# A change to a kernel

A Trainium2 kernel in Tile. Each change is traced through the code before it is run; then its result is given, and at the end why.

## The inputs

From the reference program:

~~~python
D_MODEL = 1024
BATCH = 1
SEQ = 1024
DEPTH = 1
DEC_BATCH = 8
DEC_SEQ = 16
PAST_LEN = 512
CHUNK = 64
EPS = 1e-6
SSD_HEADS = 16
SSD_HEAD_DIM = 64
D_SSM = SSD_HEADS * SSD_HEAD_DIM
SSD_GROUPS = 2
D_STATE = 128
CONV_W = 4
D_CONV = D_SSM + 2 * SSD_GROUPS * D_STATE
FOX_HEADS = 8
FOX_HEAD_DIM = 64
D_FOX = FOX_HEADS * FOX_HEAD_DIM
Q_BLOCK = 128
D_MIX = D_SSM + D_FOX
SPLIT_SIZES = (D_SSM, D_CONV, SSD_HEADS, D_FOX, D_FOX, D_FOX, FOX_HEADS)
D_IN_PROJ = sum(SPLIT_SIZES)
D_FF = 4 * D_MODEL
kernel_name = "hybrid_ssd_fox_streaming_step"
_first_inputs = setup_inputs
_narrow_inputs = setup_inputs
~~~

The reference program's inputs, by name, type and shape:

~~~text
x_prompt: float32 [1, 1024, 1024]
x_sample: float32 [8, 16, 1024]
cache_k: float32 [1, 8, 512, 8, 64]
cache_v: float32 [1, 8, 512, 8, 64]
cache_logf: float32 [1, 8, 512, 8]
state_ssm: float32 [1, 8, 16, 64, 128]
state_conv: float32 [1, 8, 3, 1536]
norm1_w: float32 [1, 1024]
w_in: float32 [1, 1024, 4120]
conv_w: float32 [1, 4, 1536]
conv_b: float32 [1, 1536]
dt_bias: float32 [1, 16]
A_log: float32 [1, 16]
D_skip: float32 [1, 16]
ssd_norm_w: float32 [1, 1024]
f_bias: float32 [1, 8]
q_norm_w: float32 [1, 64]
k_norm_w: float32 [1, 64]
w_out: float32 [1, 1536, 1024]
norm2_w: float32 [1, 1024]
w_up: float32 [1, 1024, 4096]
w_down: float32 [1, 4096, 1024]
~~~

## The kernel

This version passes the check below. Parts that the changes do not touch are left out, as marked.

~~~python
from contextlib import contextmanager
import concourse.bass as bass
import concourse.tile as tile
from concourse import mybir
F32 = mybir.dt.float32
F32R = mybir.dt.float32r
I32 = mybir.dt.int32
AF = mybir.ActivationFunctionType
ALU = mybir.AluOpType
AX = mybir.AxisListType
PSUM = bass.MemoryType.PSUM
DRAM = bass.MemoryType.DRAM
P = 128
D_MODEL = 1024
SEQ = 1024
NB = 8
TS = 16
PAST = 512
T = SEQ + NB * TS
NT = T // P
NTP = SEQ // P
TB = 384
NTB = T // TB
KD = D_MODEL // P
HS = 16
HF = 8
DF = 4096
EPS = 1e-6
NEG = -1e30
class Trunk:
    def __init__(self, nc, tc, I, O):
        self.nc, self.tc, self.I, self.O = nc, tc, I, O
        self.n = 0
    def pool(self, name, bufs=1, side="left", space=None):
        kw = dict(name=name, bufs=bufs, reuse_waits="tile")
        if space is not None:
            kw["space"] = space
        else:
            kw["side"] = side
        g = self.tc.tile_pool(**kw)
        return g
    def t(self, pool, shape, dt, tag, bufs=None):
        self.n += 1
        kw = {} if bufs is None else {"bufs": bufs}
        return pool.tile(shape, dt, tag=tag, name=f"{tag}_{self.n}", **kw)
    @contextmanager
    def later(self, by=1000000):
        self.tc.cur_priority += by
        try:
            yield
        finally:
            self.tc.cur_priority -= by
    def rsqrt(self, pool, v, out, n):
        nc = self.nc
        ti = self.t(pool, [P, n], I32, "rs_i")
# ... lines 56 to 61 left out
        for it in range(3):
            nc.vector.tensor_tensor(a, y, y, op=ALU.mult)
            nc.vector.tensor_tensor(a, a, xh, op=ALU.mult)
            nc.vector.scalar_tensor_tensor(out if it == 2 else y, a, 1.5, y, op0=ALU.add, op1=ALU.mult)
    def split(self, src, n, raw_pool, pool, tag, bufs, lo="v"):
        nc = self.nc
        raw = self.t(raw_pool, [P, n], F32, "wraw")
        nc.sync.dma_start(raw, src)
        w = self.t(pool, [P, 2, n], F32R, tag, bufs)
        nc.scalar.activation(w[:, 0, :], raw, AF.Copy)
        eng = nc.vector if lo == "v" else nc.gpsimd
        eng.tensor_tensor(w[:, 1, :], raw, w[:, 0, :].bitcast(F32), op=ALU.subtract)
        return w
    def mm(self, out, lhsT, rhs, start, stop):
        self.nc.tensor.matmul(out, lhsT, rhs, start=start, stop=stop)
    def consts(self):
        nc, I = self.nc, self.I
        p = self.cp0
# ... lines 80 to 101 left out
        nc.sync.dma_start(self.w1, I["n1w"])
    def load_x(self, tb, pr):
        nc, I = self.nc, self.I
        xh = self.t(self.xp, [P, 2, KD, TB], F32R, f"xh{tb}")
# ... lines 106 to 130 left out
        with self.later():
            self.bcast_tok(pr, r, self.r1b[:, tb * TB:(tb + 1) * TB])
    def bcast_tok(self, pool, r, out):
        nc = self.nc
        ps = self.t(self.ps, [P, 512], F32, "t")
        for j in range(3):
            dg = self.t(pool, [P, P], F32, "diag", 2)
            nc.vector.tensor_scalar(dg, self.c["ident"], r[:, j:j + 1], None, op0=ALU.mult)
            self.mm(ps[:, j * P:(j + 1) * P], self.c["ones"], dg, True, True)
        nc.scalar.activation(out, ps[:, :TB], AF.Copy)
    def qkv(self):
        nc, I, O, c = self.nc, self.I, self.O, self.c
        dp = self.dp
# ... lines 144 to 146 left out
        with self.pool("wq", 6, "right") as wp, self.pool("wqr", 3, "right") as wr, \
# ... lines 148 to 152 left out
            for g in range(4):
# ... lines 154 to 198 left out
                for i in range(NT):
# ... lines 200 to 203 left out
                    if i % 4 == 3:
                        half, i0 = i // 4, i - 3
                        for w in range(2):
# ... lines 207 to 209 left out
                            if w == 0:
# ... lines 211 to 214 left out
                                for h in range(2):
                                    for e in range(2):
                                        nc.sync.dma_start(
                                            self.Qd[g][i0:i0 + 4, 64 * e:64 * e + 64, h, :, :].rearrange("i p l t -> p i (l t)"),
                                            st[64 * h:64 * h + 64].rearrange("p i l t -> p i (l t)").bitcast(F32))
                            else:
                                st = self.t(p2, [P, 2, 512], F32R, "kst")
                                nc.scalar.activation(st[:, 0, :], ps, AF.Copy)
                                nc.vector.tensor_tensor(st[:, 1, :], ps, st[:, 0, :].bitcast(F32), op=ALU.subtract)
                                for h in range(2):
                                    for e in range(2):
                                        nc.sync.dma_start(self.KSd[g][h, 64 * e:64 * e + 64, half * 512:(half + 1) * 512],
                                                          st[64 * h:64 * h + 64, e, :].bitcast(F32))
                nc.sync.dma_start(O["kx"][:, :, sl].rearrange("i p d -> p i d"), qkv[:, :, 128:256])
                ps = self.t(self.ps, [P, 512], F32, "t")
                nc.tensor.transpose(ps[:, 0:P], qkv[:, NT - 1, 0:P], c["ident"])
                nc.tensor.transpose(ps[:, P:2 * P], qkv[:, NT - 1, P:2 * P], c["ident"])
                nc.vector.tensor_copy(self.qTs[:, g, :], ps[:, 0:P])
                nc.vector.tensor_copy(self.kTs[:, g, :], ps[:, P:2 * P])
                nc.scalar.activation(self.vs[:, g, :], qkv[:, NT - 1, 256:384], AF.Copy)
    def gates(self):
        nc, I, O, c = self.nc, self.I, self.O, self.c
        with self.pool("g1", 1) as p:
            N = NT * 24
            fl = lambda a: a.rearrange("p a b -> p (a b)")
            y = self.dtf
            nc.vector.tensor_tensor(y, y, self.bias24.unsqueeze(1).to_broadcast([P, NT, 24]), op=ALU.add)
            e = self.t(p, [P, N], F32, "e")
            z = self.t(p, [P, N], F32, "z")
            z2 = self.t(p, [P, N], F32, "z2")
            q = self.t(p, [P, N], F32, "q")
            yf = fl(y)
            nc.vector.tensor_scalar(e, yf, -1.0, None, op0=ALU.mult)
            nc.vector.tensor_tensor(e, e, yf, op=ALU.min)
            nc.scalar.activation(e, e, AF.Exp)
            nc.vector.tensor_scalar(z, e, 2.0, None, op0=ALU.add)
            nc.vector.reciprocal(z, z)
            nc.vector.tensor_tensor(z, z, e, op=ALU.mult)
            nc.vector.tensor_tensor(z2, z, z, op=ALU.mult)
            nc.vector.tensor_scalar(q, z2, 1.0 / 19, None, op0=ALU.mult)
            for m in (17, 15, 13, 11, 9, 7, 5, 3):
                nc.vector.scalar_tensor_tensor(q, q, 1.0 / m, z2, op0=ALU.add, op1=ALU.mult)
            nc.vector.tensor_scalar(z, z, 2.0, None, op0=ALU.mult)
            nc.vector.scalar_tensor_tensor(q, q, 1.0, z, op0=ALU.add, op1=ALU.mult)
            q3 = q.rearrange("p (a b) -> p a b", b=24)
            nc.vector.scalar_tensor_tensor(self.dt, y[:, :, 0:16], 0.0, q3[:, :, 0:16], op0=ALU.max, op1=ALU.add)
            nc.vector.scalar_tensor_tensor(self.lf, y[:, :, 16:24], 0.0, q3[:, :, 16:24], op0=ALU.min, op1=ALU.subtract)
            nc.gpsimd.dma_start(O["lf"], self.lf)
    def scans(self):
        nc, I, c = self.nc, self.I, self.c
        cp, dp = self.cp, self.dp
        with self.pool("sc1", 1) as p:
            al = self.t(p, [P, HS], F32, "al")
            nc.sync.dma_start(al, I["alog"].partition_broadcast(P))
            nc.scalar.activation(al, al, AF.Exp)
            dA = self.t(p, [P, NT, HS], F32, "dA")
            nc.vector.scalar_tensor_tensor(dA, self.dt, -1.0, al.unsqueeze(1).to_broadcast([P, NT, HS]),
                                           op0=ALU.mult, op1=ALU.mult)
            dAs = self.t(p, [P, NB, HS], F32, "dAs")
# ... lines 274 to 277 left out
            fl = lambda a: a.rearrange("p a b -> p (a b)")
            self.mm(ps[:, 0:128], c["tri"], fl(dA[:, 0:NTP, :]), True, True)
            self.mm(ps[:, 128:144], c["btri"], dA[:, NTP, :], True, True)
            self.mm(ps[:, 144:272], c["ones"], fl(dA[:, 0:NTP, :]), True, True)
            self.mm(ps[:, 272:288], c["bon"], dA[:, NTP, :], True, True)
            self.mm(ps[:, 288:416], c["ones"], fl(dAs), True, True)
            acs = self.acs
            tot = self.t(p, [P, 272], F32, "tot")
            nc.vector.tensor_copy(fl(acs), ps[:, 0:144])
            nc.vector.tensor_scalar(fl(self.nacs), fl(acs), -1.0, None, op0=ALU.mult)
            nc.vector.tensor_copy(tot, ps[:, 144:416])
            nc.vector.tensor_tensor(fl(self.tail), tot[:, 0:144], fl(acs), op=ALU.subtract)
            nc.vector.tensor_scalar(fl(self.tail), fl(self.tail), 0.0, None, op0=ALU.min)
            nc.scalar.activation(fl(self.tail), fl(self.tail), AF.Exp)
            nc.scalar.activation(fl(self.dec), tot[:, 0:128], AF.Exp)
            nc.scalar.activation(fl(self.decs), tot[:, 144:272], AF.Exp)
            self.acsTd = self.t(dp, [NT * HS, P], F32, "acsTd")
            pt = self.t(self.ps, [P, 512], F32, "t")
            nc.tensor.transpose(pt[:, 0:P], fl(acs)[:, 0:128], c["ident"])
# ... lines 297 to 307 left out
            ps = self.t(self.ps, [P, 512], F32, "s")
            self.mm(ps[:, 0:64], c["tri"], fl(lf[:, 0:NTP, :]), True, False)
            self.mm(ps[:, 0:64], c["ones"], fl(pre), False, True)
            self.mm(ps[:, 64:72], c["btri"], lf[:, NTP, :], True, True)
            nc.vector.tensor_copy(fl(self.cF), ps[:, 0:64])
            cn = self.t(p, [P, HF], F32, "cn")
# ... lines 314 to 319 left out
            cT = self.t(p, [P, 3 * P], F32, "cT")
            nc.vector.tensor_scalar(cT[0:64, 0:P], pt[0:64, 0:P], -1.0, None, op0=ALU.mult)
            nc.vector.tensor_copy(cT[0:HF, P:2 * P], pt[0:HF, P:2 * P])
            nc.vector.tensor_scalar(cT[0:HF, 2 * P:3 * P], pt[0:HF, P:2 * P], -1.0, None, op0=ALU.mult)
            nc.sync.dma_start(self.ncTd, cT[0:64, 0:P])
            nc.sync.dma_start(self.cnTd[0], cT[0:HF, P:2 * P])
# ... lines 326 to 332 left out
            ps = self.t(self.ps, [P, 512], F32, "s")
            self.mm(ps[:, 0:256], c["sl"], fl(lc), True, False)
            self.mm(ps[:, 0:256], c["ones"], fl(suf), False, True)
            nk = self.t(p, [P, 4, NB * HF], F32, "nk")
            nc.vector.tensor_copy(fl(nk), ps[:, 0:256])
# ... lines 338 to 343 left out
            nc.sync.dma_start(self.nckTd, nT)
    def dense_in(self, order):
        nc, I, O, c = self.nc, self.I, self.O, self.c
        dp = self.dp
        wp, wr, p = self.wp, self.wr, self.dtmp
        for cb in order:
            ws = [self.split(I["wch"][cb, :, h * 512:(h + 1) * 512], 512, wr, wp, "wc", 4, "vg"[h]) for h in range(2)]
            isz = cb < 8
            if not isz:
# ... lines 353 to 359 left out
            for tb in range(NTB):
                ps = self.t(self.ps, [P, 512], F32, "d")
                xh = self.xh[tb]
                for k in range(KD):
                    w = ws[k // 4]
                    o = (k % 4) * P
                    self.mm(ps[:, :TB], w[:, 0, o:o + P], xh[:, 0, k, :], k == 0, False)
                    self.mm(ps[:, :TB], w[:, 0, o:o + P], xh[:, 1, k, :], False, False)
                    self.mm(ps[:, :TB], w[:, 1, o:o + P], xh[:, 0, k, :], False, k == KD - 1)
                with self.later(-1010000):
                    if isz:
                        nc.vector.tensor_tensor(xr[:, tb * TB:(tb + 1) * TB], ps[:, :TB],
# ... lines 372 to 397 left out
            if isz:
                nc.sync.dma_start(self.zD[cb // 4][:, cb % 4].rearrange("c p t -> p c t"),
                                  th.rearrange("p (c t) -> p c t", t=TB))
                yield 11.7
                continue
            if b < 8:
# ... lines 404 to 406 left out
            nc.sync.dma_start(dst.rearrange("c p t -> p c t"), th.rearrange("p (c t) -> p c t", t=P))
            yield 11.7
    def fox_prompt(self):
        nc, c = self.nc, self.c
        with self.pool("fx", 2) as p:
            for g in range(4):
# ... lines 413 to 422 left out
                for i in range(NTP):
                    W = (i + 1) * P
# ... lines 425 to 430 left out
                    for h in range(2):
                        D = self.t(p, [P, SEQ], F32, "D", 4)
# ... lines 433 to 435 left out
                                                fill=NEG, base=0, channel_multiplier=1)
                        np_ = (W + 511) // 512
                        for a in range(np_):
                            lo, hi = a * 512, min(W, a * 512 + 512)
                            ps = self.t(self.ps, [P, 512], F32, "s")
                            self.mm(ps[:, :hi - lo], q[:, h, 0, :], ks[h][:, lo:hi], True, False)
                            self.mm(ps[:, :hi - lo], q[:, h, 1, :], ks[h][:, lo:hi], False, True)
                            nc.vector.tensor_tensor_reduce(D[:, lo:hi], ps[:, :hi - lo], D[:, lo:hi], 1.0, -3.4e38,
                                                           op0=ALU.add, op1=ALU.max, accum_out=sm[:, 4 * h + a:4 * h + a + 1])
                        nm = sm[:, 4 * h + 2:4 * h + 3]
                        nc.vector.tensor_reduce(nm, sm[:, 4 * h:4 * h + np_], axis=AX.X, op=ALU.max, negate=True)
                        sl = sm[:, 4 * h + 3:4 * h + 4]
                        nc.scalar.activation(D[:, :W], D[:, :W], AF.Exp, bias=nm, accum_out=sl)
                        nc.vector.reciprocal(sl, sl)
                        if h == 0:
                            nc.gpsimd.tensor_scalar(D[:, :W], D[:, :W], sl, 1.0, op0=ALU.mult, op1=ALU.mult)
                        else:
                            nc.scalar.activation(D[:, :W], D[:, :W], AF.Copy, scale=sl)
                        pt = self.t(p, [P, SEQ], F32, "pt", 3)
                        for a in range(np_):
                            lo, hi = a * 512, min(W, a * 512 + 512)
                            ps = self.t(self.ps, [P, 512], F32, "t")
                            for j in range(lo, hi, P):
                                nc.tensor.transpose(ps[:, j - lo:j - lo + P], D[:, j:j + P], c["ident"])
                            if h == 0:
                                nc.scalar.activation(pt[:, lo:hi], ps[:, :hi - lo], AF.Copy)
                            else:
                                nc.vector.tensor_copy(pt[:, lo:hi], ps[:, :hi - lo])
                        pts.append(pt)
                    o = (i % 4) * P
                    for j in range(i + 1):
                        for h in range(2):
                            self.mm(po[64 * h:64 * h + 64, o:o + P], v[:, j, 64 * h:64 * h + 64],
                                    pts[h][:, j * P:(j + 1) * P], j == 0, j == i)
                    if i % 4 == 3:
                        st = self.t(p, [P, 2, 512], F32R, "st", 1)
                        nc.scalar.activation(st[:, 0, :], po, AF.Copy)
                        nc.vector.tensor_tensor(st[:, 1, :], po, st[:, 0, :].bitcast(F32), op=ALU.subtract)
                        nc.sync.dma_start(self.mFd[g][:, :, (i - 3) * P:(i + 1) * P], st.bitcast(F32))
                    yield 0.7 * (i + 1)
    def fox_sample(self):
        nc, I, c = self.nc, self.I, self.c
        with self.pool("fs", 2) as p:
            qb = self.t(p, [P, 4, NB, 32], F32, "qb", 1)
            nc.gpsimd.memset(qb, 0.0)
            q4 = self.qTs.rearrange("p g (b t) -> p g b t", t=TS)
            nc.vector.tensor_copy(qb[0:64, :, :, 0:TS], q4[0:64])
            nc.vector.tensor_copy(qb[64:128, :, :, TS:32], q4[64:128])
            cq = self.t(p, [P, NB], F32, "cq", 1)
            nbn = self.t(p, [P, NB, TS], F32, "nbn", 1)
            mk = self.t(p, [P, TS], F32, "mk", 1)
            mk0 = self.t(p, [TS, TS], F32, "mk0", 1)
            nc.gpsimd.memset(mk0, 0.0)
            nc.gpsimd.affine_select(mk0, mk0, pattern=[[-1, TS]], compare_op=ALU.is_ge, fill=NEG, base=0, channel_multiplier=1)
            mkd = self.t(self.dp, [TS, TS], F32, "mkd")
            nc.sync.dma_start(mkd, mk0)
            for h in range(HF):
                sl = slice(h * TS, (h + 1) * TS)
                nc.sync.dma_start(cq[sl, :], self.cnTd[0, h].rearrange("(b t) -> t b", t=TS))
                nc.sync.dma_start(nbn[sl].rearrange("p b t -> p (b t)"), self.cnTd[1, h].partition_broadcast(TS))
                nc.sync.dma_start(mk[sl, :], mkd)
            psn = self.t(self.ps, [P, 512], F32, "s")
            for b in range(NB):
                for g in range(4):
                    self.mm(psn[32 * g:32 * g + 32, b * TS:(b + 1) * TS], qb[:, g, b, :],
                            self.kTs[:, g, b * TS:(b + 1) * TS], True, True)
            ln = self.t(p, [P, NB, TS], F32, "ln", 1)
            nc.vector.tensor_tensor(nbn, nbn, cq.unsqueeze(2).to_broadcast([P, NB, TS]), op=ALU.add)
            nc.vector.tensor_tensor(nbn, nbn, mk.unsqueeze(1).to_broadcast([P, NB, TS]), op=ALU.add)
            nc.vector.tensor_tensor(ln, nbn, psn[:, 0:P].rearrange("p (b t) -> p b t", t=TS), op=ALU.add)
            oS = self.t(p, [P, 4, P], F32, "oS", 1)
            for b in range(NB):
                kt = self.t(p, [P, 4, PAST], F32, "kt")
                nc.sync.dma_start(kt, I["ckT"][b])
                v = self.t(p, [P, 4, 512], F32, "cv")
                nc.sync.dma_start(v, I["cv"][b])
                D = self.t(p, [P, PAST + P], F32, "D")
                for h in range(HF):
                    nc.sync.dma_start(D[h * TS:(h + 1) * TS, 0:PAST], self.nckTd[b * HF + h].partition_broadcast(TS))
                nc.gpsimd.memset(D[:, PAST:], 0.0)
                ps = self.t(self.ps, [P, 512], F32, "s")
                for g in range(4):
                    self.mm(ps[32 * g:32 * g + 32, :], qb[:, g, b, :], kt[:, g, :], True, True)
                sm = self.t(p, [P, 8], F32, "sm")
                nc.vector.tensor_scalar(D[:, 0:PAST], D[:, 0:PAST], cq[:, b:b + 1], None, op0=ALU.add)
                nc.vector.tensor_tensor_reduce(D[:, 0:PAST], ps, D[:, 0:PAST], 1.0, -3.4e38,
                                               op0=ALU.add, op1=ALU.max, accum_out=sm[:, 0:1])
                nc.vector.tensor_reduce(sm[:, 1:2], ln[:, b, :], axis=AX.X, op=ALU.max)
                nc.vector.tensor_reduce(sm[:, 2:3], sm[:, 0:2], axis=AX.X, op=ALU.max, negate=True)
                nc.scalar.activation(D[:, 0:PAST], D[:, 0:PAST], AF.Exp, bias=sm[:, 2:3], accum_out=sm[:, 3:4])
                dn = D[:, PAST + b * TS:PAST + (b + 1) * TS]
                nc.scalar.activation(dn, ln[:, b, :], AF.Exp, bias=sm[:, 2:3], accum_out=sm[:, 4:5])
                nc.vector.tensor_tensor(sm[:, 5:6], sm[:, 3:4], sm[:, 4:5], op=ALU.add)
                nc.vector.reciprocal(sm[:, 5:6], sm[:, 5:6])
                nc.vector.tensor_scalar(D, D, sm[:, 5:6], None, op0=ALU.mult)
                pt = self.t(p, [P, 5, P], F32, "pt")
                ps = self.t(self.ps, [P, 512], F32, "t")
# ... lines 533 to 549 left out
                nc.vector.tensor_copy(oS[64:128, :, b * TS:(b + 1) * TS], p4[64:128, :, TS:32])
                yield 3.4
            st = self.t(p, [P, 2, 4, P], F32R, "st", 1)
            nc.scalar.activation(st[:, 0], oS, AF.Copy)
            nc.vector.tensor_tensor(st[:, 1], oS, st[:, 0].bitcast(F32), op=ALU.subtract)
            for g in range(4):
                nc.sync.dma_start(self.mFd[g][:, :, SEQ:T], st[:, :, g, :].bitcast(F32))
            yield 0.1
    def ssd(self, g):
        nc, I, O, c = self.nc, self.I, self.O, self.c
        p = self.sp
        acsT = self.acsTd.rearrange("(c h) t -> c h t", h=HS)
        yg = self.yg[g]
        st = None
        for ch in range(NT):
            smp = ch == NTP
# ... lines 566 to 571 left out
            M = self.t(p, [P, 8, P], F32, "M", 2)
            nc.sync.dma_start(M, acsT[ch, 8 * g:8 * g + 8, :].partition_broadcast(P))
            E = self.t(p, [P, 4, P], F32, "E", 2)
# ... lines 575 to 578 left out
            ps = self.t(self.ps, [P, 512], F32, "t")
            self.mm(ps[:, 0:P], bt, ct, True, True)
            nc.tensor.transpose(ps[:, P:2 * P], bt, c["ident"])
            cb = self.t(p, [P, P], F32, "cb", 2)
# ... lines 583 to 594 left out
            for j in range(4):
                nc.tensor.transpose(ps[:, j * P:(j + 1) * P], x[:, j, :], c["ident"])
            xd = self.t(p, [P, 8, 64], F32, "xd", 2)
            nc.vector.tensor_tensor(xd, ps.rearrange("p (h d) -> p h d", d=64),
                                    self.dt[:, ch, 8 * g:8 * g + 8].unsqueeze(2).to_broadcast([P, 8, 64]), op=ALU.mult)
            xt = self.t(p, [P, 8, 64], F32, "xt", 2)
            nc.gpsimd.tensor_tensor(xt, xd, self.tail[:, ch, 8 * g:8 * g + 8].unsqueeze(2).to_broadcast([P, 8, 64]), op=ALU.mult)
            xtf = xt.rearrange("p h d -> p (h d)")
            pd = self.t(self.ps, [P, 512], F32, "o")
            for j in range(4):
                for e in range(2):
                    h = 2 * j + e
                    self.mm(pd[64 * e:64 * e + 64, j * P:(j + 1) * P], xd[:, h, :], M[:, h, :], True, True)
            ygc = yg[:, :, ch * P:(ch + 1) * P]
            pd4 = pd.rearrange("p (a b) -> p a b", b=P)
            if ch > 0:
                po = self.t(self.ps, [P, 512], F32, "s")
                if not smp:
                    for j in range(4):
                        self.mm(po[:, j * P:(j + 1) * P], st[:, j * P:(j + 1) * P], ct, True, True)
                else:
                    for b in range(NB):
                        sb = self.t(p, [P, 512], F32, "sb", 2)
                        nc.sync.dma_start(sb, I["ssT"][b, :, g * 512:(g + 1) * 512])
                        for j in range(4):
                            o = j * P + b * TS
                            self.mm(po[:, o:o + TS], sb[:, j * P:(j + 1) * P], ct[:, b * TS:(b + 1) * TS], True, True)
                        bkb = self.t(p, [P, P], F32, "bkb", 2)
                        nc.vector.tensor_scalar(bkb, bk, c["bon"][:, b * TS:b * TS + 1], None, op0=ALU.mult)
                        pn = self.t(self.ps, [P, 512], F32, "t")
                        self.mm(pn, bkb, xtf, True, True)
                        s8 = sb.rearrange("p (h d) -> p h d", d=64)
                        nc.gpsimd.tensor_tensor(s8, s8, self.decs[:, b, 8 * g:8 * g + 8].unsqueeze(2).to_broadcast([P, 8, 64]), op=ALU.mult)
                        nc.vector.tensor_tensor(sb, pn, sb, op=ALU.add)
                        nc.sync.dma_start(O["sssm"][b, :, g * 512:(g + 1) * 512], sb)
                nc.vector.tensor_tensor(ygc, po.rearrange("p (a b) -> p a b", b=P), E, op=ALU.mult)
                nc.vector.tensor_tensor(ygc, pd4, ygc, op=ALU.add)
            else:
                nc.scalar.activation(ygc, pd4, AF.Copy)
            if not smp:
                pn = self.t(self.ps, [P, 512], F32, "t")
                self.mm(pn, bk, xtf, True, True)
                sn = self.t(p, [P, 512], F32, "st", 2)
                if ch == 0:
                    nc.vector.tensor_copy(sn, pn)
                else:
                    nc.gpsimd.tensor_tensor(sn.rearrange("p (h d) -> p h d", d=64), st.rearrange("p (h d) -> p h d", d=64),
                                            self.dec[:, ch, 8 * g:8 * g + 8].unsqueeze(2).to_broadcast([P, 8, 64]), op=ALU.mult)
                    nc.vector.tensor_tensor(sn, pn, sn, op=ALU.add)
                st = sn
                if ch == NTP - 1:
                    nc.sync.dma_start(O["pssm"][:, g * 512:(g + 1) * 512], st)
            yield 7.0 if not smp else 18.0
    def mix_fox(self):
        nc = self.nc
        mx = self.t(self.mxp, [P, 2, 4, T], F32R, "mx")
        for g in range(4):
            nc.sync.dma_start(mx[:, :, g, :].bitcast(F32), self.mFd[g])
        return mx
    def mix_ssd(self, g):
        nc = self.nc
        p = self.mtp
        mx = self.t(self.mxp, [P, 2, 4, T], F32R, "mx")
        for tb in range(NTB):
            ts = slice(tb * TB, (tb + 1) * TB)
            y = self.yg[g][:, :, ts]
            z = self.t(p, [P, 4, TB], F32, "z", 1)
            nc.sync.dma_start(z, self.zD[g][tb].rearrange("j p t -> p j t"))
            x = self.t(p, [P, 4, TB], F32, "x", 1)
            for j in range(3):
                nc.sync.dma_start(x[:, :, j * P:(j + 1) * P], self.xD[g][3 * tb + j].rearrange("b p t -> p b t"))
            for j in range(4):
                nc.vector.scalar_tensor_tensor(y[:, j, :], x[:, j, :], self.dsk[:, 4 * g + j:4 * g + j + 1], y[:, j, :],
                                               op0=ALU.mult, op1=ALU.add)
            nc.vector.tensor_tensor(y, y, z, op=ALU.mult)
            nc.scalar.activation(z, y, AF.Square)
            sq = self.t(p, [P, TB], F32, "sq", 1)
            nc.vector.tensor_reduce(sq, z.rearrange("p j t -> p t j"), axis=AX.X, op=ALU.add)
            v = self.t(p, [P, 3], F32, "v", 2)
            rv = self.t(p, [P, 3], F32, "rv", 2)
            ps = self.t(self.ps, [P, 512], F32, "t")
            for j in range(3):
                self.mm(ps[:, j:j + 1], sq[:, j * P:(j + 1) * P], self.c["ones"][:, 0:1], True, True)
            nc.vector.tensor_scalar(v, ps[:, 0:3], 1.0 / 512, EPS, op0=ALU.mult, op1=ALU.add)
            self.rsqrt(p, v, rv, 3)
            rb = self.t(p, [P, TB], F32, "rb", 2)
            self.bcast_tok(p, rv, rb)
            for j in range(4):
                s = y[:, j, :]
                nc.vector.scalar_tensor_tensor(s, s, self.snw[:, 4 * g + j:4 * g + j + 1], rb, op0=ALU.mult, op1=ALU.mult)
            nc.scalar.activation(mx[:, 0, :, ts], y, AF.Copy)
            nc.vector.tensor_tensor(mx[:, 1, :, ts], y, mx[:, 0, :, ts].bitcast(F32), op=ALU.subtract)
        return mx
    def out_part(self, part, mx, last):
        nc = self.nc
        for m in range(KD):
            w = self.split(self.I["wo"][part, :, m * 512:(m + 1) * 512], 512, self.wr3, self.wp3, "wo", 3, "g")
            for tb in range(NTB):
                ts = slice(tb * TB, (tb + 1) * TB)
                ps = self.t(self.ps, [P, 512], F32, "d")
                for k in range(4):
                    o = k * P
                    self.mm(ps[:, :TB], w[:, 0, o:o + P], mx[:, 0, k, ts], k == 0, False)
                    self.mm(ps[:, :TB], w[:, 0, o:o + P], mx[:, 1, k, ts], False, False)
                    self.mm(ps[:, :TB], w[:, 1, o:o + P], mx[:, 0, k, ts], False, k == 3)
                xx = self.x2[tb][:, m, :]
                nc.vector.tensor_tensor(xx, ps[:, :TB], xx, op=ALU.add)
                if last:
                    self.norm2_block(tb, m)
            yield 5.9
    def norm2_block(self, tb, m):
        nc = self.nc
        p = self.n2p
# ... lines 708 to 717 left out
        if m == KD - 1:
            ps = self.t(self.ps, [P, 512], F32, "t")
            for j in range(3):
                self.mm(ps[:, j:j + 1], acc[:, j * P:(j + 1) * P], self.c["ones"][:, 0:1], True, True)
            v = self.t(p, [P, 3], F32, "n2v", 2)
            rv = self.t(p, [P, 3], F32, "n2r", 2)
# ... lines 724 to 726 left out
    def mlp(self):
        nc, I, O = self.nc, self.I, self.O
        NG = DF // 512
        with self.pool("mw", 5) as wp, self.pool("mr", 3) as wr, self.pool("mh", 6) as hp, self.pool("mt", 2) as p:
            hid = {}
            def up(f):
                ws = [self.split(I["wu"][f, :, i * 512:(i + 1) * 512], 512, wr, wp, "w", 5) for i in range(2)]
                h = hid[f] = self.t(hp, [P, 2, T], F32R, "h")
                for tb in range(NTB):
                    ps = self.t(self.ps, [P, 512], F32, "d")
                    xw = self.xw[tb]
                    for k in range(KD):
                        o = (k % 4) * P
                        w = ws[k // 4]
                        self.mm(ps[:, :TB], w[:, 0, o:o + P], xw[:, 0, k, :], k == 0, False)
                        self.mm(ps[:, :TB], w[:, 0, o:o + P], xw[:, 1, k, :], False, False)
                        self.mm(ps[:, :TB], w[:, 1, o:o + P], xw[:, 0, k, :], False, k == KD - 1)
                    ts = slice(tb * TB, (tb + 1) * TB)
                    r = self.t(p, [P, TB], F32, "r")
# ... lines 746 to 748 left out
                    nc.gpsimd.tensor_tensor(h[:, 1, ts], r, h[:, 0, ts].bitcast(F32), op=ALU.subtract)
            def down(g):
                for m in range(KD):
                    w = self.split(I["wd"][g, :, m * 512:(m + 1) * 512], 512, wr, wp, "w", 5)
                    for tb in range(NTB):
                        ts = slice(tb * TB, (tb + 1) * TB)
                        ps = self.t(self.ps, [P, 512], F32, "s")
                        for k in range(4):
                            o = k * P
                            h = hid[4 * g + k]
                            self.mm(ps[:, :TB], w[:, 0, o:o + P], h[:, 0, ts], k == 0, False)
                            self.mm(ps[:, :TB], w[:, 0, o:o + P], h[:, 1, ts], False, False)
                            self.mm(ps[:, :TB], w[:, 1, o:o + P], h[:, 0, ts], False, k == 3)
                        xx = self.x2[tb][:, m, :]
                        nc.vector.tensor_tensor(xx, ps[:, :TB], xx, op=ALU.add)
# ... lines 764 to 769 left out
            for g in range(NG):
# ... lines 771 to 774 left out
                if g + 1 < NG:
                    up(4 * g + 6)
                    up(4 * g + 7)
    def weave(self, dense, chain):
        for _ in chain:
            pass
        with self.later():
            for _ in dense:
                pass
    def build(self):
        nc, tc, I, O = self.nc, self.tc, self.I, self.O
        from contextlib import ExitStack
        from itertools import chain
        with ExitStack() as es:
            self.cp0 = es.enter_context(self.pool("const0"))
            c1 = ExitStack()
            self.cp = cp = c1.enter_context(self.pool("const1"))
            self.dp = dp = es.enter_context(self.tc.tile_pool(name="dram", bufs=1, space=DRAM))
            self.ps = es.enter_context(self.pool("psum", 2, space=PSUM))
            self.consts()
            ld = lambda nm, shape, src: (lambda t: (nc.sync.dma_start(t, src), t)[1])(self.t(cp, shape, F32, nm))
            self.rstd1 = self.t(cp, [P, NT], F32, "rstd1")
            self.rstd2 = self.t(cp, [P, NT], F32, "rstd2")
            self.rg = [self.t(cp, [P, NT], F32, f"rg{g}") for g in range(2)]
            self.rgr = [self.t(cp, [P, NT], F32, f"rgr{g}") for g in range(2)]
            self.r1b = self.t(cp, [P, T], F32, "r1b")
            self.dtf = self.t(cp, [P, NT, 24], F32, "dtf")
            self.dt = self.t(cp, [P, NT, HS], F32, "dt")
            self.lf = self.t(cp, [P, NT, HF], F32, "lf")
            self.acs = self.t(cp, [P, NT, HS], F32, "acs")
            self.nacs = self.t(cp, [P, NT, HS], F32, "nacs")
            self.tail = self.t(cp, [P, NT, HS], F32, "tail")
            self.dec = self.t(cp, [P, NTP, HS], F32, "dec")
            self.decs = self.t(cp, [P, NB, HS], F32, "decs")
            self.cF = self.t(cp, [P, NTP, HF], F32, "cF")
            self.bias24 = self.t(cp, [P, 24], F32, "bias24")
            nc.sync.dma_start(self.bias24, I["bias24"].partition_broadcast(P))
            self.cwh = ld("cwh", [P, 12, 4], I["cw"])
            self.cbh = ld("cbh", [P, 12], I["cb"])
            self.cprev = ld("cprev", [P, 12, NB, 3], I["sconv"])
            self.dsk = ld("dsk", [P, 8], I["dsk"])
            self.snw = ld("snw", [P, 8], I["snw"])
            self.w2 = self.t(self.cp0, [P, KD], F32, "w2")
            nc.sync.dma_start(self.w2, I["n2w"])
            nc.vector.tensor_scalar(self.cwh, self.cwh, 0.5, None, op0=ALU.mult)
            nc.vector.tensor_scalar(self.cbh, self.cbh, 0.5, None, op0=ALU.mult)
            self.pcv = self.t(cp, [P, 12, 3], F32, "pcv")
            self.scv = self.t(cp, [P, 12, NB, 3], F32, "scv")
            self.qTs = self.t(cp, [P, 4, P], F32, "qTs")
            self.kTs = self.t(cp, [P, 4, P], F32, "kTs")
            self.vs = self.t(cp, [P, 4, P], F32, "vs")
            self.xD = [self.t(dp, [NT, 4, P, P], F32, f"xD{g}") for g in range(2)]
            self.zD = [self.t(dp, [NTB, 4, P, TB], F32, f"zD{g}") for g in range(2)]
            self.bcD = [self.t(dp, [NT, P, P], F32, f"bcD{g}") for g in range(4)]
            self.mFd = [self.t(dp, [P, 2, T], F32, f"mFd{g}") for g in range(4)]
            xs = ExitStack()
            self.xp = xs.enter_context(self.pool("xh", 1, "right"))
            self.qkv()
            self.scans()
            ws = ExitStack()
            self.wp = ws.enter_context(self.pool("wc", 5, "right"))
            self.wr = ws.enter_context(self.pool("wcr", 3, "right"))
            with self.pool("dx", 1, "right") as self.dtmp:
                fox = chain(self.fox_prompt(), self.fox_sample())
                self.weave(self.dense_in([16, 17, 18, 19] + list(range(8, 16))), fox)
            nc.sync.dma_start(O["pconv"], self.pcv)
            nc.sync.dma_start(O["sconv_o"], self.scv)
            self.yg = [None, None]
            y0 = ExitStack()
            p = y0.enter_context(self.pool("yg0", 1))
            self.yg[0] = self.t(p, [P, 4, T], F32, "yg0")
            ss = ExitStack()
            self.sp = ss.enter_context(self.pool("ssd", 2))
            with self.pool("dz", 1, "right") as self.dtmp:
                self.r1bh = self.t(self.dtmp, [P, T], F32, "r1bh")
                nc.vector.tensor_scalar(self.r1bh, self.r1b, 0.5, None, op0=ALU.mult)
                self.weave(self.dense_in(list(range(8))), self.ssd(0))
            ws.close()
            xs.close()
            x2s, y1, ws = ExitStack(), ExitStack(), ExitStack()
            x2p = x2s.enter_context(self.pool("x2", 1, "right"))
            self.x2 = []
            for tb in range(NTB):
                x2 = self.t(x2p, [P, KD, TB], F32, f"x2{tb}")
                nc.sync.dma_start(x2, I["xT"][tb])
                self.x2.append(x2)
            self.wp3 = ws.enter_context(self.pool("wo", 3, "right"))
            self.wr3 = ws.enter_context(self.pool("wor", 2, "right"))
            self.mxp = ws.enter_context(self.pool("mx", 1, "right"))
            p = y1.enter_context(self.pool("yg1", 1, "right"))
            self.yg[1] = self.t(p, [P, 4, T], F32, "yg1")
            self.mtp = y1.enter_context(self.pool("mt", 2, "right"))
            def outs():
                yield from self.out_part(0, self.mix_fox(), False)
                yield from self.out_part(1, self.mix_ssd(0), False)
            self.weave(outs(), self.ssd(1))
            ss.close()
            y0.close()
            mx = self.mix_ssd(1)
            y1.close()
            c1.close()
            with self.pool("xw", 1) as xwp:
                self.r2b = self.t(xwp, [P, T], F32, "r2b")
                self.xw = [self.t(xwp, [P, 2, KD, TB], F32R, f"xw{tb}") for tb in range(NTB)]
                with self.pool("n2", 1) as self.n2p:
                    self.n2a = [self.t(self.n2p, [P, TB], F32, f"n2a{tb}") for tb in range(NTB)]
                    for _ in self.out_part(2, mx, True):
                        pass
                ws.close()
                self.mlp()
            x2s.close()
def layout(inp):
    import numpy as np
    g = {k: np.asarray(v) for k, v in inp.items()}
    a = {}
    x = np.concatenate([g["x_prompt"].reshape(SEQ, D_MODEL), g["x_sample"].reshape(NB * TS, D_MODEL)], 0)
    a["xT"] = x.T.reshape(KD, P, NTB, TB).transpose(2, 1, 0, 3)
    w = g["w_in"][0]
    oz, oc, od, oq, ok, ov, of = 0, 1024, 2560, 2576, 3088, 3600, 4112
    gs = []
    for i in range(4):
        cols = [w[:, o + i * P:o + (i + 1) * P] for o in (oq, ok, ov)]
        if i == 0:
            cols = [w[:, od:od + 16], w[:, of:of + 8]] + cols
        m = np.concatenate(cols, 1)
        gs.append(m.reshape(KD, P, -1).transpose(1, 0, 2).reshape(P, -1))
    a["wq0"] = gs[0]
    a["wq"] = np.stack(gs[1:])
    ch = w[:, :2560].reshape(KD, P, 20, P).transpose(2, 1, 0, 3)
    a["wch"] = ch.reshape(20, P, KD * P)
    a["n1w"] = g["norm1_w"][0].reshape(KD, P).T
    a["qkw"] = np.stack([g["q_norm_w"][0], g["k_norm_w"][0]])
    a["wo"] = g["w_out"][0].reshape(3, 4, P, KD, P)[[2, 0, 1]].transpose(0, 2, 3, 1, 4).reshape(3, P, -1)
    a["wu"] = g["w_up"][0].reshape(KD, P, DF // P, P).transpose(2, 1, 0, 3).reshape(DF // P, P, -1)
    a["wd"] = g["w_down"][0].reshape(DF // 512, 4, P, KD, P).transpose(0, 2, 3, 1, 4).reshape(DF // 512, P, -1)
    a["n2w"] = g["norm2_w"][0].reshape(KD, P).T
    a["alog"] = g["A_log"][0]
    a["clf"] = g["cache_logf"][0].reshape(NB, 4, P, HF).transpose(2, 1, 0, 3).reshape(P, 4, NB * HF)
    a["ckT"] = g["cache_k"][0].reshape(NB, PAST, 4, P).transpose(0, 3, 2, 1)
    a["cv"] = g["cache_v"][0].reshape(NB, 4, P, 512).transpose(0, 2, 1, 3)
    a["ssT"] = g["state_ssm"][0].reshape(NB, 1024, P).transpose(0, 2, 1)
    a["sconv"] = g["state_conv"][0].reshape(NB, 3, 12, P).transpose(3, 2, 0, 1)
# ... lines 917 to 922 left out
OUTS = {"yT": (D_MODEL, T), "kx": (NT, P, 512), "vx": (NT, P, 512), "lf": (P, NT, HF), "pssm": (P, 1024),
        "sssm": (NB, P, 1024), "pconv": (P, 12, 3), "sconv_o": (P, 12, NB, 3)}
def kernel(**inputs):
    import numpy as np
    import concourse.bacc as _bacc
    from concourse.bass_utils import run_bass_kernel_spmd as _run
    nc = _bacc.Bacc("TRN2", target_bir_lowering=False, num_devices=1)
    arrays = layout(inputs)
    I = {k: nc.dram_tensor("in_" + k, v.shape, mybir.dt.from_np(v.dtype), kind="ExternalInput").ap()
         for k, v in arrays.items()}
    O = {k: nc.dram_tensor("out_" + k, s, F32, kind="ExternalOutput").ap() for k, s in OUTS.items()}
    with tile.TileContext(nc, schedule_with_timeline_sim=True) as tc:
        Trunk(nc, tc, I, O).build()
    res = _run(nc, [{"in_" + k: v for k, v in arrays.items()}], core_ids=[0]).results[0]
# ... lines 937 to 952 left out
~~~

## The check

Each version is built for the chip and then run in the instruction-level simulator with its race detector on. The run must end, and the outputs must be finite and agree with the reference within bounds. A version can fail by a data race, a semaphore race, a deadlock, NaN or inf, wrong values, a read of memory that it has not written, or a refusal by the build. The simulator fills memory that was never written with NaN and refuses most reads of bytes that still belong to an earlier tile. Tile gives a tile its slot at its first write; tiles of one tag take their slots in the order in which the code first writes them, while other ready work may be reordered; a deadlock over slots is found when the kernel is built.

## Change 1, to the kernel above

~~~diff
--- before.py
+++ after.py
@@ -475,7 +475,8 @@
                     yield 0.7 * (i + 1)
     def fox_sample(self):
         nc, I, c = self.nc, self.I, self.c
-        with self.pool("fs", 2) as p:
+        p = self.fsp
+        if True:
             qb = self.t(p, [P, 4, NB, 32], F32, "qb", 1)
             nc.gpsimd.memset(qb, 0.0)
             q4 = self.qTs.rearrange("p g (b t) -> p g b t", t=TS)
@@ -835,23 +836,30 @@
             self.wp = ws.enter_context(self.pool("wc", 5, "right"))
             self.wr = ws.enter_context(self.pool("wcr", 3, "right"))
             with self.pool("dx", 1, "right") as self.dtmp:
-                fox = chain(self.fox_prompt(), self.fox_sample())
-                self.weave(self.dense_in([16, 17, 18, 19] + list(range(8, 16))), fox)
+                self.weave(self.dense_in([16, 17, 18, 19] + list(range(8, 16))), self.fox_prompt())
             nc.sync.dma_start(O["pconv"], self.pcv)
             nc.sync.dma_start(O["sconv_o"], self.scv)
-            self.yg = [None, None]
-            y0 = ExitStack()
-            p = y0.enter_context(self.pool("yg0", 1))
-            self.yg[0] = self.t(p, [P, 4, T], F32, "yg0")
-            ss = ExitStack()
-            self.sp = ss.enter_context(self.pool("ssd", 2))
-            with self.pool("dz", 1, "right") as self.dtmp:
+            with self.pool("dz", 1, "right") as self.dtmp, self.later():
                 self.r1bh = self.t(self.dtmp, [P, T], F32, "r1bh")
                 nc.vector.tensor_scalar(self.r1bh, self.r1b, 0.5, None, op0=ALU.mult)
-                self.weave(self.dense_in(list(range(8))), self.ssd(0))
+                for _ in self.dense_in(list(range(8))):
+                    pass
             ws.close()
             xs.close()
-            x2s, y1, ws = ExitStack(), ExitStack(), ExitStack()
+            y0, ss = ExitStack(), ExitStack()
+            p = y0.enter_context(self.pool("yg", 1))
+            self.yg = [self.t(p, [P, 4, T], F32, f"yg{g}") for g in range(2)]
+            self.sp = ss.enter_context(self.pool("ssd", 2))
+            with self.pool("fs", 2, "right") as self.fsp:
+                fs = self.fox_sample()
+                sd = [self.ssd(0), self.ssd(1)]
+                for i in range(NT):
+                    next(fs, None)
+                    for q in sd:
+                        next(q)
+                for _ in chain(fs, *sd):
+                    pass
+            x2s, ws = ExitStack(), ExitStack()
             x2p = x2s.enter_context(self.pool("x2", 1, "right"))
             self.x2 = []
             for tb in range(NTB):
@@ -861,17 +869,15 @@
             self.wp3 = ws.enter_context(self.pool("wo", 3, "right"))
             self.wr3 = ws.enter_context(self.pool("wor", 2, "right"))
             self.mxp = ws.enter_context(self.pool("mx", 1, "right"))
-            p = y1.enter_context(self.pool("yg1", 1, "right"))
-            self.yg[1] = self.t(p, [P, 4, T], F32, "yg1")
-            self.mtp = y1.enter_context(self.pool("mt", 2, "right"))
-            def outs():
-                yield from self.out_part(0, self.mix_fox(), False)
-                yield from self.out_part(1, self.mix_ssd(0), False)
-            self.weave(outs(), self.ssd(1))
+            with self.later():
+                for _ in self.out_part(0, self.mix_fox(), False):
+                    pass
             ss.close()
+            with self.pool("mt", 2) as self.mtp:
+                for _ in self.out_part(1, self.mix_ssd(0), False):
+                    pass
+                mx = self.mix_ssd(1)
             y0.close()
-            mx = self.mix_ssd(1)
-            y1.close()
             c1.close()
             with self.pool("xw", 1) as xwp:
                 self.r2b = self.t(xwp, [P, T], F32, "r2b")
~~~

### Trace

1. Hunks in order.
 - `fox_sample`: the local pool `fs` gives way to `p = self.fsp`, the same kind of pool (bufs 2) opened by the caller on the right side.
 - `build`, dense phase 1: the woven chain is now `self.fox_prompt()` alone.
 - `build`, dense phase 2: `dense_in(0..7)` runs alone inside pool `dz` and `self.later()`. `ws` and `xs` close after it.
 - New left pools: `yg` with tags `yg0`, `yg1`, and `ssd` (default bufs 2). New right pool: `fs`.
 - New loop: nine trips of `next(fs, None)`, then one step of `ssd(0)` and one of `ssd(1)`, and then a drain of all three.
 - Tail: `x2`, `wo`, `wor` and `mx` stay on the right. `out_part(0)` is under `later()`. `ss` closes, `mt` opens on the left, then come `mix_ssd(0)`, `out_part(1)` and `mix_ssd(1)`, and then `y0` and `c1` close.

2. Names. `self.fsp` is bound by `with self.pool("fs", 2, "right") as self.fsp` before `fs = self.fox_sample()`, and the generator body runs at the first `next`. `self.sp` is set before `self.ssd(0)` starts. `self.yg` is a list of two tiles before `yg = self.yg[g]`. `self.mtp` is set before either `mix_ssd`. All names are bound in time.

3. Does `fox_sample` read live data now that it runs later? It reads `self.qTs`, `self.kTs` and `self.vs` from `const1`, which closes only at `c1.close()`, and `self.cnTd`, `self.nckTd`, written by the `dma_start` lines in `scans`, which was called earlier. Its results go to `self.mFd[g][:, :, SEQ:T]`, and `mix_fox` reads `self.mFd[g]` afterwards in code order. The tile dependencies cover that read.

4. Pool nesting. Left: const0, const1, yg, ssd. `ss.close()` pops ssd, `mt` is pushed and popped, then `y0` and `c1` pop, so every close takes the top. Right: xh, wc, wcr, then `dx` and later `dz`, popped by `ws` and `xs`; then `fs` alone, then x2, wo, wor, mx. Nesting holds.

5. Space. At the `out_part(0)` stage the left side holds an extra `yg1` of 4·1152·4 = 18432 bytes, but the right side has lost that same `yg1` and also `mt`. The total is below that of the former stage. At the fs stage the right side has dropped `xh` (3·24576 bytes) and the weights, while `fs` has about 16 KiB for `kt`, 16 KiB for `cv` and smaller tiles. This is not near the limit.

6. Generator lengths. `fox_sample` yields 8 times in the batch loop and once at the end, 9 in all; an extra call would be met by the `None` default. `ssd` yields once per chunk, `NT` = 9. Nine `next(q)` calls reach the ninth yield without StopIteration. The drain then ends each one.

7. Question: do two live `ssd` generators fit the shared pool `self.sp`? Most tiles are used within one chunk: `xd`, `xt`, `cb`, `M`, `E`, `sb` and `bkb`, each with bufs 2. Between two yields one generator traces a whole chunk, so g0's chunk finishes in code order before g1's chunk takes the next slot. For tiles that end inside a chunk, alternation looks like a longer single sequence. Lines 566-571, 575-578 and 583-594 of `ssd` are left out, so their tiles are not judged.

8. The exception is the running state. The lines are:
 `sn = self.t(p, [P, 512], F32, "st", 2)`
 `nc.gpsimd.tensor_tensor(sn.rearrange(...), st.rearrange(...), self.dec[...], op=ALU.mult)`
 `st = sn`
 Tag `st` has exactly 2 slots, and each `st` lives from its own chunk into the next chunk of the same generator.

9. The passing code with one generator at a time: ch 0 writes A in slot 0. Ch 1 first-writes B in slot 1 while reading A, after which A is released. Ch 2 first-writes C in slot 0 while reading B. Two slots suffice for one chain.

10. The new loop, trip i = 0. `ssd(0)` ch 0 first-writes S0.0 by `nc.vector.tensor_copy(sn, pn)` in slot 0. `ssd(1)` ch 0 first-writes S1.0 in slot 1. Both slots are taken, and both tiles still have readers to come.

11. Trip i = 1, `ssd(0)` ch 1. The matmuls `self.mm(po[...], st[...], ct, True, True)` read S0.0. Then the gpsimd `tensor_tensor` has to first-write S0.1 and reads S0.0. S0.1 is the third tile of tag `st`, so a slot must be freed.
 - Slot 0 is free only when all accessors of S0.0 are done, and this gpsimd instruction is itself one of them.
 - Slot 1 is free only when the accessors of S1.0 are done. The last of those is the gpsimd instruction of `ssd(1)` ch 1, which first-writes S1.1.

12. Could S1.1 go first and free slot 1? Tiles of one tag are first written in code order, and S1.1 comes after S0.1. It would also need a slot of its own, with both held by S0.0 and S1.0 and S1.0 read by that same instruction. Neither order makes progress. Three slots would be needed for S0.1 with S0.0 and S1.0 live, and there are two.

13. Could something shorten S0.0's life? `O["pssm"]` is only written at `ch == NTP - 1`. The read of `st` in the gpsimd multiply is unconditional for 0 < ch < 8, and the tile object is passed by `st = sn` with no copy. The write to `sn` is to a different tile from `st`, so it is no in-place update. The cycle has no dependence on timing or priority: the instruction waits for a release that waits for the instruction.

14. PSUM. Tags `s`, `t`, `o` and `d` are allocated and drained within a chunk in the printed `ssd` lines. In `fox_sample` `psn` is drained into `ln` before the first yield. No tile in the printed lines is carried across a yield there.

15. Tail phase. `mx` has one slot: fox's tile is last read by `out_part(0)`, and `mix_ssd(0)` writes the next. `out_part(0)` has a lower priority but needs nothing that `mix_ssd(0)` holds: it uses `wo`, `wraw`, PSUM `d` and `x2`, while `mix_ssd` uses `mt` and PSUM `t`. The same order holds for `out_part(1)` before `mix_ssd(1)`. No cycle arises there.

16. `dz` under `later()`: `r1bh` is written before its readers, and those depend on it by tile. Priority alters only the order of ready work.

17. Weighing. The only fault found is the slot cycle on tag `st` of pool `ssd`, met at the second chunk of `ssd(0)` on every schedule. Slots are resolved when the kernel is built, so nothing is simulated before it. No space or operand refusal stands ahead of it in the printed lines. The forecast is a deadlock found by the build.

Verdict before the run: it deadlocks (chance of passing: 3 in 100).

### Result

The version deadlocked.

~~~text
DeadlockException: Deadlock detected!
Tile sb_1273_7695 (needed by I-7696, InstDMACopy from kernel.py::619) is waiting for a slot of tag 'sb' of pool 'ssd' (bufs=2); all of that tag's slots are held by sb_1267_7669, sb_1270_7682.
Tile wraw_1618_9776 (needed by I-9777, InstDMACopy from kernel.py::69) is waiting for a slot of tag 'wraw' of pool 'mr' (bufs=3); all of that tag's slots are held by wraw_1605_9670, wraw_1607_9675, wraw_1616_9771.
Tile st_991_6415 (needed by I-6416, InstTensorTensor from kernel.py::642) is waiting for a slot of tag 'st' of pool 'ssd' (bufs=2); all of that tag's slots are held by st_951_6235, st_965_6289.
Tile D_1091_6859 (needed by I-6868, InstMemset from kernel.py::516) is waiting for a slot of tag 'D' of pool 'fs' (bufs=2); all of that tag's slots are held by D_1009_6483, D_1050_6671.
Tile E_1063_6741 (needed by I-6742, InstDMACopy from kernel.py::578) is waiting for a slot of tag 'E' of pool 'ssd' (bufs=2); all of that tag's slots are held by E_1022_6553, E_1037_6614.
Tile cv_1090_6857 (needed by I-6858, InstDMACopy from kernel.py::512) is waiting for a slot of tag 'cv' of pool 'fs' (bufs=2); all of that tag's slots are held by cv_1008_6481, cv_1049_6669.
Tile kt_1130_7043 (needed by I-7044, InstDMACopy from kernel.py::510) is waiting for a slot of tag 'kt' of pool 'fs' (bufs=2); all of that tag's slots are held by kt_1048_6667, kt_1089_6855.
Tile bt_1060_6735 (needed by I-6736, InstDMACopy from kernel.py::570) is waiting for a slot of tag 'bt' of pool 'ssd' (bufs=2); all of that tag's slots are held by bt_1019_6547, bt_1034_6608.
Tile ct_1061_6737 (needed by I-6738, InstDMACopy from kernel.py::572) is waiting for a slot of tag 'ct' of pool 'ssd' (bufs=2); all of that tag's slots are held by ct_1020_6549, ct_1035_6610.
Tile x_1059_6733 (needed by I-6734, InstDMACopy from kernel.py::568) is waiting for a slot of tag 'x' of pool 'ssd' (bufs=2); all of that tag's slots are held by x_1018_6545, x_1033_6606.
[cut]
~~~

## Trying a fix

Steps 10 to 12 found it: `st_991_6415`, wanted by I-6416 at kernel.py::642, is S0.1, and its holders `st_951_6235` and `st_965_6289` are S0.0 and S1.0. The repair must give each group's chain its own two slots. The message is cut.

~~~diff
--- before.py
+++ after.py
@@ -636,5 +636,5 @@
                 pn = self.t(self.ps, [P, 512], F32, "t")
                 self.mm(pn, bk, xtf, True, True)
-                sn = self.t(p, [P, 512], F32, "st", 2)
+                sn = self.t(p, [P, 512], F32, f"st{g}", 2)
                 if ch == 0:
                     nc.vector.tensor_copy(sn, pn)
~~~

Tags `st0` and `st1` each serve one chain, where a new state and its predecessor need exactly the two slots. The pool `ssd` grows by 4096 bytes per partition, which the absence of `xh` and later of `mt` on the right should cover. No other tile in the printed lines of `ssd` crosses a yield. The remaining risk is a left-out tile carried between chunks, or a fault hidden behind the deadlock. Chance of passing: 88 in 100.

The patched version passed the check.

The run confirms that two slots per chain remove the deadlock, and that the left-out lines and the space hide no second fault under this check; the patched version was not run on a chip. The patch cures the fault and adds no order between the chains. It gives up no part of the change, only 4096 bytes per partition. The try's "must" is too strong: by the count in step 12, three slots on one tag would leave a slot for each new state while the two old ones are live. That repair was not tried.

## Why change 1 failed

The rule that decides the case has two parts. The stated check gives the first: a tile takes its slot at its first write, and tiles of one tag are first written in code order. The second, that a slot is freed only after the last access to its tile, is not in that statement; the deadlock and its repair agree with it.

Before the change the two `ssd` generators ran in separate weaves, so one chain alternated over the two slots of `st`.

On a chip. The build stops while the instructions are being ordered, so no program exists and nothing reaches a chip.

The trace in hindsight. The forecast was right, and by the real cause. Steps 8 to 12 decided it.

Step 8 is loose in one detail: "each `st` lives from its own chunk into the next chunk". The states of chunks 0 to 6 do. The state of chunk 7 is last read by the `O["pssm"]` store in its own chunk, since chunk 8 takes the `smp` branch and reads `sb`.

Two details outside the cause are wrong. Step 1 lists `ssd` among the new pools, but the code before the change already opens it on the left with bufs 2, and the change only moves it. Step 14 names PSUM tag `d` for the printed `ssd` lines, which use only `s`, `t` and `o`.

Step 7 left the tiles on left-out lines unjudged. The patched version changes only the `st` tag, so those tiles, the pool nesting, the PSUM tags and the `mx` order of steps 4, 14 and 15 hold there under the check. So does the space of step 5, with the 4096 bytes added.

To carry over. When two generators are interleaved on one shared pool, count for each tag the tiles that live across a yield. If at some first write every slot holds a tile whose last access is that same instruction, or must come after it through data or through the order of first writes, the build deadlocks; more slots or a tag per chain can cure it.
